# A change to a kernel

A Trainium2 kernel in raw Bass. Each change is traced through the code before it is run; then its result is given, and at the end why.

## The inputs

From the reference program:

~~~python
D_MODEL = 2048
BATCH = 1
SEQ = 256
DEPTH = 2
N_A = DEPTH // 2
N_B = DEPTH - N_A
SSM_WIDTH = D_MODEL
SSM_GROUP = 16
SSM_GROUPS = SSM_WIDTH // SSM_GROUP
SSM_STATE = 64
N_HEADS = 16
N_KV = 4
HPG = N_HEADS // N_KV
HEAD_DIM = D_MODEL // N_HEADS
ATT_WIDTH = N_HEADS * HEAD_DIM
N_BRANCH = 3
CMP_LEN = 32
CMP_STRIDE = 16
SEL_LEN = 64
SEL_TOPK = 16
WINDOW = 512
WIN_QBLOCK = 128
SEL_QCHUNK = 32
SEL_BONUS = 1e3
NEG = -1e30
EPS = 1e-6
DEPTH_2 = 1
GDN_HEADS = 8
GDN_HEAD_DIM = 128
GDN_WIDTH = GDN_HEADS * GDN_HEAD_DIM
GDN_CONV = 4
GDN_CHUNK = 64
MOBA_HEADS = 8
MOBA_HEAD_DIM = 128
MOBA_WIDTH = MOBA_HEADS * MOBA_HEAD_DIM
MOBA_BLOCK = 256
MOBA_TOPK = 3
MOBA_Q_CHUNK = 16
REL_BUCKETS = 32
REL_MAX_DIST = 2048
D_FF = ((8 * D_MODEL // 3 + 255) // 256) * 256
PROJ_SPLITS = (GDN_WIDTH,) * 4 + (GDN_HEADS,) * 2 + (MOBA_WIDTH,) * 3 + (D_MODEL,) * 2
D_PROJ = sum(PROJ_SPLITS)
RMS_EPS = 1e-6
NEG_INF = -1e30
_drawn_inputs = setup_inputs
def setup_inputs(seed=0):
    out = dict(first_inputs(seed))
    for name, value in second_inputs(seed + 1).items():
        if name != "x":
            out[name + "_2"] = value
    return out
def setup_inputs(seed=0):
    import zlib
    import numpy as np
    out = dict(_drawn_inputs(seed))
    spreads = {}
    factors = {'norm_g': 8.0,
     'mod_b': 8.0,
     'ssm_lam_re': 8.0,
     'ssm_b_glu': 8.0,
     'kv_norm_g': 8.0,
     'kv_mod_b': 8.0,
     'cmp_pe': 8.0,
     'cmp_b1': 8.0,
     'cmp_b2': 26.499,
     'q_norm_w_2': 6.084,
     'k_norm_w_2': 5.703}
    for name, (base, spread) in spreads.items():
        noise = np.random.default_rng([zlib.crc32(name.encode()), seed]).standard_normal(out[name].shape)
        drawn = base * np.exp(spread * noise) if base else spread * noise
        out[name] = __import__('jax').numpy.asarray(drawn.astype(out[name].dtype))
    for name, factor in factors.items():
        out[name] = (out[name] * factor).astype(out[name].dtype)
    return out
~~~

## The kernel

This version passes the check below. Parts that the changes do not touch are left out, as marked.

~~~python
import math
from contextlib import ExitStack
import numpy as np
import concourse.bass as bass
import concourse.mybir as mybir
F32 = mybir.dt.float32
ALU = mybir.AluOpType
ACT = mybir.ActivationFunctionType
AX_X = mybir.AxisListType.X
ds = bass.ds
P = 128
T = 256
TT = T // P
D = 2048
KD = D // P
QUARTER = KD // 4
RING = 4
SLOT_COLS = 256
SLOT = KD * SLOT_COLS
G, N, CG = 128, 64, 16
STILES = G * N // P
SBLOCKS = STILES // 4
# ... lines 23 to 32 left out
ROUND = 1.5 * 2.0 ** 23
TWO_PI = 2.0 * math.pi
TURN = float(np.nextafter(np.float32(TWO_PI), np.float32(0)))
TWO_PI_HI = 6.28125
TWO_PI_LO = TWO_PI - TWO_PI_HI
COLS = [("final_g", 16), ("mix_g", 16), ("ffn_g", 16), ("conv_w", 96), ("q_norm", 1), ("k_norm", 1), ("o_norm", 1),
        ("c", 16), ("norm_g", 32), ("mod_b", 128), ("kv_norm_g", 16), ("ssm_d", 16), ("b_glu", 16),
        ("cmp_b1", 2), ("cmp_b2", 2), ("pe", 64), ("lam_re", 64), ("lam_im", 64)]
COL = {}
for _name, _n in COLS:
    COL[_name] = (sum(n for _, n in COLS[:len(COL)]), _n)
NCOLS = sum(n for _, n in COLS)
CONSTS = [("ident", 128), ("causal", 256), ("cum", 128), ("same", 128), ("decay_neg", 128),
          ("strict", 64), ("cmp_neg", 30), ("cmp_one", 30), ("iota", 256)]
CON = {}
# ... lines 48 to 61 stand in the diff
MOD0 = 16
STEPS = 8
LATE = [("zc", 8), ("zs", 16), ("o", 8), ("gdn", 12), ("za", 4), ("qb", 4), ("kb", 4), ("vb", 4),
        ("ga", 8), ("gb", 4), ("gb2", 4), ("bra", 8), ("brb", 8), ("out2", 8)]
LRING = 3
LBASE = {n: sum(c for _, c in LATE[:k]) for k, (n, _) in enumerate(LATE)}
LCOUNT = dict(LATE)
LSLOTS = sum(c for _, c in LATE)
EARLY = sum(n for _, n in ORDER)
SPLIT = {"zc": range(8), "zs": range(16), "o": range(1, 8), "ga": range(1, 8), "gb": range(4), "gb2": range(4),
         "bra": range(1, 8), "brb": (1, 2, 3, 5, 6), "out2": range(1, 8)}
SPLITS = [(n, k) for n, _ in LATE if n in SPLIT for k in SPLIT[n]]
SPLIT_INDEX = {x: m for m, x in enumerate(SPLITS)}
ACTED = ("zc", "zs", "ga", "gb", "gb2")
ACT_BASE = {n: sum(len(SPLIT[m]) for m in ACTED[:k]) for k, n in enumerate(ACTED)}
TURNS = {n: 4 * k for k, n in enumerate(m for m in MIXED if m not in ROWS)}
def build(nc, t):
    ctx = ExitStack()
    with ctx:
        def sb(name, shape):
            return ctx.enter_context(nc.sbuf_tensor(name, shape, F32))
        def sem(name):
            return ctx.enter_context(nc.semaphore(name))
# ... lines 85 to 102 left out
        mod = sb("mod", [P, 128])
# ... lines 104 to 106 left out
        bank = [ctx.enter_context(nc.psum_tensor(f"bank{k}", [P, 512], F32)) for k in range(RING)]
# ... lines 108 to 112 left out
        def col(name, lo=0, n=None):
            o, m = COL[name]
            return cols[:, o + lo:o + lo + (m - lo if n is None else n)]
# ... lines 116 to 125 left out
        SH0, SC0, GT0, KSH, KSC, SH1, SC1, GT1 = (mod[:, 16 * k:16 * k + 16] for k in range(8))
# ... lines 127 to 131 left out
        products = sem("products")
# ... lines 133 to 138 left out
        cols_ready = sem("cols_ready")
# ... lines 140 to 149 left out
        def load(sp, n, r, src):
            dst, from_ = src
            wait_free(sp, n, r)
            sp.dma_start(dst(ring[:, n % RING, :]), from_).then_inc(weights_in[n % RING], 16)
        def stream(sp, name, src):
            steps(sp, name, lambda i, k: load(sp, BASE[name] + k, i, src(i, k)), COUNT[name])
        def mod0_slot(m):
            return (m if m < 4 else 3 * (m // 2) - 1 + m % 2), 8 * (m % 2) + m // 2
        def slice_slot(step):
            return min(4 + 3 * step, BASE["u"] - 1)
        def whole(name, k):
            return (lambda slot: slot[:, 0:SLOT]), t["t_" + name][k]
        def stream_mod0(sp):
            for m in range(2):
                n, tile = mod0_slot(m)
                load(sp, n, 0, whole("mod", tile))
            for step in range(STEPS):
                for m in (2 * step + 2, 2 * step + 3):
                    if m < MOD0:
                        n, tile = mod0_slot(m)
                        load(sp, n, 0, whole("mod", tile))
                load(sp, slice_slot(step), 0, ((lambda slot: slot[:, 0:SLOT // 2]), t["t_uk"][step]))
        U_ROOMS = [arena[:, 4096:8192], xT[:].rearrange("p j n -> p (j n)")]
        u_in = [sem(f"u_in{q}") for q in range(2)]
        u_drained = sem("u_drained")
        def sp_u_rest(sp):
            def dense_load(m):
                if m == 0:
                    sp.wait_ge(k0_ready, 1)
                elif m == 1:
                    sp.wait_ge(h_steps, STEPS)
                else:
                    sp.wait_ge(products, 4 + m - 1)
                sp.dma_start(U_ROOMS[m % 2], t["t_u"][m]).then_inc(u_in[m % 2], 16)
            def pair_load(p):
                for x, (n, r) in enumerate(mod_slots("u", p // 2, p % 2)):
                    load(sp, n, r, whole("mod", 2 * PAIRS["u"] + 2 * p + x))
            pair_load(0)
# ... lines 188 to 196 stand in the diff
                    for x, (n, r) in enumerate(mod_slots(name, i, p)):
                        load(sp, n, r, mod_src(i, 2 * PAIRS[name] + 2 * p + x))
                for p in range(2):
                    for k in (2 * p, 2 * p + 1):
                        n, r = place(name, i, k)
                        load(sp, n, r, src(i, k))
                        if k % 2 == 0:
                            rows(p)
        def tiles_of(name, count=SLOT):
            view = t["t_" + name]
            def src(i, k):
                from_ = view[k:k + 1] if isinstance(i, int) and i == 0 else view[ds(4 * i + k, 1)]
                return (lambda slot: slot[:, 0:count]), from_.rearrange("o p n -> (o p) n")
            return src
        def steps(eng, name, body, count=None):
            count = DENSE[name] if count is None else count
            if count // 4 > 1:
                with eng.Fori(0, count // 4) as i:
                    for k in range(4):
                        body(i, k)
            else:
                for k in range(count - count % 4):
                    body(0, k)
            for k in range(count - count % 4, count):
                body(0, k)
# ... lines 222 to 227 stand in the diff
        def slot_ready(pe, name, i, k):
            n, r = place(name, i, k)
            wait_landed(pe, n, r)
            wait_free(pe, n, r)
            return n % RING
        def dense(pe, name, act, kd=KD, ready=None):
            def body(i, k):
                s = slot_ready(pe, name, i, k)
                w = ring[:, s, :].rearrange("p (j n) -> p j n", n=SLOT_COLS)
                for f in range(2):
                    for j in range(kd):
                        if ready and k == 0 and f == 0 and j % ready[2] == 0:
                            pe.wait_ge(ready[0], ready[1] + j // ready[2] + 1)
                        last = nc.tensor.matmul(bank[s][:, T * f:T * f + T], w[:, j, P * f:P * f + P], act[:, j, :],
                                                start=j == 0, stop=j == kd - 1)
                last.then_inc(products, 1)
            if name not in TURNS:
                steps(pe, name, body)
                return
# ... lines 247 to 252 stand in the diff
        def pe_u_tile(step, o):
            w = ring[:, slice_slot(step) % RING, 0:SLOT // 2].rearrange("p (j n) -> p j n", j=2)
            for j in range(2):
                last = nc.tensor.matmul(bank[o // 2][:, T * (o % 2):T * (o % 2) + T], w[:, j, P * o:P * o + P],
                                        hT[:, 2 * step + j, :], start=step == 0 and j == 0 and o % 2 == 0,
                                        stop=step == STEPS - 1 and j == 1 and o % 2 == 1)
            if step == STEPS - 1 and o % 2:
                last.then_inc(products, 1)
            elif o == 7:
                last.then_inc(slot_free[slice_slot(step) % RING], 1)
        def pe_u_rest(pe):
            for m in range(4):
                pe.wait_ge(u_in[m % 2], 16 * (m // 2 + 1))
                pe.wait_ge(u_drained, m + 1)
                w = U_ROOMS[m % 2].rearrange("p (j n) -> p j n", n=SLOT_COLS)
                for f in range(2):
                    for j in range(KD):
                        last = nc.tensor.matmul(bank[m][:, T * f:T * f + T], w[:, j, P * f:P * f + P], hT[:, j, :],
                                                start=j == 0, stop=j == KD - 1)
                last.then_inc(products, 1)
                if m:
                    mod_columns(pe, "u", (m - 1) // 2, (m - 1) % 2)
        def act_u(act, first):
            for m in range(first, first + 4):
                act.wait_ge(products, m + 1)
                if m == 3:
                    act.nop().then_inc(slot_free[(BASE["u"] - 1) % RING], 1)
                act.wait_ge(params_in, 16 * N_PARAMS)
                nc.scalar.activation(u_all[:, 2 * m:2 * m + 2, :], bank[m % 4][:].rearrange("p (f n) -> p f n", f=2),
                                     ACT.Copy).then_inc(u_drained, 1)
        def dense_slot(pe, name, i, k, act, ready=None):
            s = slot_ready(pe, name, i, k)
            w = ring[:, s, :].rearrange("p (j n) -> p j n", n=SLOT_COLS)
            for f in range(2):
                for j in range(KD):
                    if ready and f == 0 and j % QUARTER == 0:
                        pe.wait_ge(ready[0], ready[1] + j // QUARTER + 1)
                    last = nc.tensor.matmul(bank[s][:, T * f:T * f + T], w[:, j, P * f:P * f + P], act[:, j, :],
                                            start=j == 0, stop=j == KD - 1)
            last.then_inc(products, 1)
        def dense_piece(s, act, first, count):
            w = ring[:, s, :].rearrange("p (j n) -> p j n", n=SLOT_COLS)
            for m in range(first, first + count):
                f, j = m // KD, m % KD
                last = nc.tensor.matmul(bank[s][:, T * f:T * f + T], w[:, j, P * f:P * f + P], act[:, j, :],
# ... lines 298 to 300 left out
        def dense_rows(pe, name, act):
            def body(i, k):
                s = slot_ready(pe, name, i, k)
                w = ring[:, s, :].rearrange("p (j n) -> p j n", n=SLOT_COLS)
                for f in range(TT):
                    for j in range(KD):
                        last = nc.tensor.matmul(bank[s][:, T * f:T * f + T], act[:, j, P * f:P * f + P], w[:, j, :],
# ... lines 308 to 312 left out
        MOD_BANK = {n: 2 + k % 2 for k, n in enumerate(TURNS)}
        MOD_AT = {n: T if n == "u" else 0 for n in TURNS}
        def mod_pair(dve, name, i, k):
            slots, acc = mod_slots(name, i, k), ACC[name]
            dve.wait_ge(acc_used, 2 * i + TURNS[name] + k + 1)
            for n, r in slots:
                wait_landed(dve, n, r)
            s0, s1 = (n % RING for n, _ in slots)
            for j in range(KD):
                at = slice(SLOT_COLS * j, SLOT_COLS * j + SLOT_COLS)
                w, a = ring[:, s0:s1 + 1:s1 - s0, at], acc[:, k % 2]
                if j == 0:
                    nc.vector.tensor_scalar(a, w, c_act[:, j:j + 1], None, ALU.mult)
                else:
                    nc.vector.scalar_tensor_tensor(a, w, c_act[:, j:j + 1], a, ALU.mult, ALU.add)
                if j < KD - 1:
                    dve.drain()
            dve.drain().then_inc(acc_ready, 1)
            for s in (s0, s1):
                nc.vector.nop().then_inc(slot_free[s], 1)
        def mod_columns(pe, name, i, k):
            def column(x, f):
                at = 512 * MOD_BANK[name] + MOD_AT[name] + 4 * k + 2 * x + f
                return aux[:, slice(8 * i + at, 8 * i + at + 1) if isinstance(i, int) else ds(8 * i + at, 1)]
            pe.wait_ge(acc_ready, 2 * i + TURNS[name] + k + 1)
            for x in range(2):
                for f in range(2):
                    last = nc.tensor.matmul(column(x, f), ACC[name][:, k % 2, x, P * f:P * f + P], ones[:, 0:1],
                                            start=True, stop=True)
            last.then_inc(acc_used, 1)
        def dve_mods(dve, name):
            with dve.Fori(0, 2) as i:
                for k in range(2):
                    mod_pair(dve, name, i, k)
            dve_mod_bias(dve, name)
        def dve_mod_bias(dve, name):
            dve.wait_ge(acc_used, TURNS[name] + 6)
            at = 4 * PAIRS[name]
            nc.vector.tensor_tensor(mod[:, at:at + 16], A(MOD_BANK[name], MOD_AT[name], 16), col("mod_b", at, 16), ALU.add)
            dve.drain()
# ... lines 353 to 372 left out
        def drain_to(act, name, dst, func=ACT.Copy, scale=1.0):
            def body(i, k):
                s = product_ready(act, name, i, k)
                at = slice(2 * k, 2 * k + 2) if isinstance(i, int) else ds(8 * i + 2 * k, 2)
                nc.scalar.activation(dst[:, at, :], bank[s][:].rearrange("p (f n) -> p f n", f=2), func,
                                     scale=scale).then_inc(slot_free[s], 1)
            steps(act, name, body)
        def wait_drained(eng, name):
            n = BASE[name] + COUNT[name] - 1
# ... lines 382 to 396 left out
        def pool_squares(pool, name):
# ... lines 398 to 404 left out
            def body(i, k):
                pool.wait_ge(sq_ready, 4 * i + first + k + 1)
                for n, room in enumerate(rooms):
# ... lines 408 to 420 left out
        def act_residual(act, name, dst, k):
            first, sq, sq_gain = SQUARES[name]
            o = COL["final_g"][0]
            def body(i, k):
                s = product_ready(act, name, i, k)
                at = ds(8 * i + 2 * k, 2)
                to, from_ = dst[:, at, :], bank[s][:].rearrange("p (f n) -> p f n", f=2)
                if name == "out":
                    to = to.rearrange("p f (c s) -> p f s c", s=2)
                    from_ = bank[s][:].rearrange("p (f s c) -> p f s c", f=2, s=2)
# ... lines 431 to 564 left out
        def dve_residual(dve, name, out, gate):
            def body(i, k):
                if name in TURNS and k % 2 == 0:
                    mod_pair(dve, name, i, k // 2)
# ... lines 569 to 581 left out
            if name in TURNS:
                dve_mod_bias(dve, name)
# ... lines 584 to 606 left out
        def late_bank(n):
            return bank[2 * (n % 2)], bank[2 * (n % 2) + 1]
        def late_half(name):
            return 4 if name in ("bra", "brb") else 8
        def late_load(sp, name, k, count=SLOT):
# ... lines 612 to 617 left out
        def late_stream(sp, name, first=0, last=None):
# ... lines 619 to 796 left out
                             (cmp_b2r, t["cmp_b2v"].to_broadcast([NCMP, P])),
                             (gdn_rows[:], t["gdn_rows"].to_broadcast([P, 16]))):
                sp.dma_start(dst, src).then_inc(params_in, 16)
        def act_start(act):
            for k in range(RING):
                act.nop().then_inc(slot_free[k], 1)
            act.wait_ge(cols_in, 48)
            nc.scalar.activation(c_act[:], col("c"), ACT.Silu).then_inc(c_ready, 1)
        def dve_start(dve):
            nc.vector.memset(ones[:], 1.0)
            nc.vector.memset(eps[:], EPS)
            dve.wait_ge(x_in, 32)
            nc.vector.reduce_sum(sel[:], ident.rearrange("p (a b) -> p a b", b=32)[:, :, 0], AX_X).then_inc(sel_ready, 1)
            dve.drain().then_inc(x_ready, 1)
        ROW_STAGE = [W[:, SLOT_COLS * k:SLOT_COLS * k + SLOT_COLS] for k in range(2)]
        FIRST_TURNED = 3
        MOD_ROWS = A(0, 0, T)
        h_steps = sem("h_steps")
        def pe_mod0(pe):
            pe.nop().then_inc(acc_used, 2)
            pe.wait_ge(c_ready, 1)
            pe.wait_ge(sel_ready, 1)
            def columns(m):
                n, tile = mod0_slot(m)
                wait_free(pe, n + RING, 0)
                mod_row_columns(ROW_STAGE[m % 2], A(1, 2 * tile, 2))
            def rows(m):
                n, _ = mod0_slot(m)
                wait_landed(pe, n, 0)
                if m == 0:
                    pe.wait_ge(std_ready, 1)
                else:
                    wait_free(pe, mod0_slot(m - 1)[0] + RING, 0)
                if m // 2 - 1 > FIRST_TURNED or m == 2 * FIRST_TURNED + 3:
                    pe.wait_ge(bT_kept, 2 * (m - 2 * FIRST_TURNED - 2))
                mod_rows(n, MOD_ROWS)
# ... lines 833 to 852 left out
            pe.wait_ge(bT_kept, SBLOCKS)
# ... lines 854 to 862 left out
        def dve_norm0(dve, step):
# ... lines 864 to 866 left out
            nc.vector.tensor_tensor(SH0[:, at], A(1, first, 2), col("mod_b", first, 2), ALU.add)
            nc.vector.tensor_tensor(SC0[:, at], A(1, 16 + first, 2), col("mod_b", 16 + first, 2), ALU.add)
            dve.drain()
            nc.vector.scalar_tensor_tensor(gain[:, at], SC0[:, at], 1.0, col("norm_g", first, 2), ALU.add, ALU.mult)
# ... lines 871 to 880 left out
        u_all, z_all = tiles(B(0)), tiles(B(1))
# ... lines 882 to 926 left out
        def dve_ssm_params(dve):
            lr, li = col("lam_re"), col("lam_im")
# ... lines 929 to 1008 left out
        def pe_transposed(pe, b):
# ... lines 1010 to 1021 left out
            if b == SBLOCKS - 1:
# ... lines 1023 to 1034 left out
        def both(x):
            return x.rearrange("p (k o n) -> p k o n", k=4, o=1).to_broadcast([P, 4, 2, P])
        def act_trig(act, b):
            act.wait_ge(frac_ready, b + 1)
            if b > 1:
                act.wait_ge(turned, b - 1)
                act.wait_ge(z_sined, b - 1)
            nc.scalar.activation(NSIN[b % 2], PH, ACT.Sin, scale=-TURN)
            nc.scalar.activation(COS[b % 2], PH, ACT.Sin, scale=TURN / 2)
            act.drain()
            nc.scalar.activation(COS[b % 2], COS[b % 2], ACT.Square)
            act.drain()
            nc.scalar.activation(COS[b % 2], COS[b % 2], ACT.Copy, scale=-2.0, bias=1.0).then_inc(trig_ready, 1)
        def z_place(b):
            m = b // 2
# ... lines 1050 to 1056 stand in the diff
            def finish(b):
                act.wait_ge(ysum_ready, b + 1)
                nc.scalar.activation(u_all[:, b, :], u_all[:, b, :], ACT.Gelu_apprx_tanh).then_inc(y_kept, 1)
            for b in range(SBLOCKS):
                if b + 1 < SBLOCKS:
                    act_trig(act, b + 1)
                if b:
                    finish(b - 1)
                if b % 2:
                    i, k, n, m, row, turn = z_place(b)
                    s = product_ready(act, "z", i, k)
                    nc.scalar.copy(z_all[:, 2 * m:2 * m + 2, :],
                                   bank[s][:].rearrange("p (f n) -> p f n", f=2)).then_inc(slot_free[s], 1)
                    act.wait_ge(rows_ready_m, MOD0 + m + 1)
                    act.wait_ge(cols_ready, MOD0 + m)
                    nc.scalar.copy(rstd[:], z_rows[:, 0:SLOT_COLS]).then_inc(slot_free[row % RING], 1)
            finish(SBLOCKS - 1)
            act.drain()
            nc.scalar.activation(B(1), B(1), ACT.Silu).then_inc(z_kept, 1)
        def pe_ssm(pe):
            def inputs(b):
                pe.wait_ge(bu_used, b + 1)
                for r in range(2):
                    for s in range(2):
                        for k in range(4):
                            rows = slice(32 * k, 32 * k + 32)
                            at = P * (2 * s + r)
                            last = nc.tensor.matmul(A(k, P * r, P), BT[rows, b, at:at + P], u_all[rows, b, P * s:P * s + P],
                                                    start=s == 0, stop=s == 1)
                last.then_inc(bu_ready, 1)
            def outputs(b):
                pe.wait_ge(turned, b + 1)
# ... lines 1089 to 1095 stand in the diff
                    nc.tensor.matmul(y[rows, 0:P], K0[rows, 32 * b:32 * b + 32], u_all[rows, b, 0:P], start=True, stop=False)
                for m, (c, z, r) in enumerate(((CA_RE, zc, 0), (CA_RE, zs, 1), (CA_IM, zs, 0), (CA_IM, zc, 1))):
                    for k in range(4):
                        rows, at = slice(32 * k, 32 * k + 32), 32 * (4 * b + k)
                        nc.tensor.matmul(y[rows, 1:P], c[:, at:at + 32], z[:, k, r, 0:P - 1], start=False, stop=m == 3)
                for m, (c, z, r) in enumerate(((C_RE, zc, 0), (C_RE, zs, 1), (C_IM, zs, 0), (C_IM, zc, 1))):
                    for k in range(4):
                        rows, at = slice(32 * k, 32 * k + 32), 32 * (4 * b + k)
                        last = nc.tensor.matmul(y[rows, P:2 * P], c[:, at:at + 32], z[:, k, r, :], start=m == 0, stop=m == 3)
                last.then_inc(y_ready, 1)
            pe.wait_ge(u_drained, 8)
            inputs(0)
# ... lines 1108 to 1114 stand in the diff
                    slot_ready(pe, "z", i, k)
                dense_piece(n % RING, hT, KD * (b % 2), KD)
                if b % 2 == 0:
                    if m:
                        old, old_turn = row_place(m - 1)
                        wait_free(pe, old + RING, old_turn)
                        mod_row_columns(rstd[:], z_rows[:, 256 + 2 * m - 2:256 + 2 * m])
# ... lines 1122 to 1130 stand in the diff
        def dve_turns(dve, b):
            dve.wait_ge(turns_ready, b + 1)
            nc.vector.tensor_scalar(ROUNDED, PH, ROUND, ROUND, ALU.add, ALU.subtract).then_inc(rounded, 1)
        def dve_ssm(dve):
# ... lines 1135 to 1141 stand in the diff
                z, ms, zc = planes(Z[b % 2]), planes(MS), planes(ZC)
                w = aux[:].rearrange("p (k x n) -> p k x n", k=4, x=4)[:, :, 0:2, :]
                co, si = COS[b % 2], NSIN[b % 2]
                dve.wait_ge(trig_ready, b + 1)
                dve.wait_ge(bu_ready, b + 1)
                dve.wait_ge(frac_ready, min(b + 2, SBLOCKS))
                v.tensor_tensor(ms, w, both(si), ALU.mult)
                if b > 1:
                    dve.wait_ge(z_sined, b - 1)
                v.tensor_tensor(z, w, both(co), ALU.mult).then_inc(bu_used, 1)
                dve.drain()
                v.tensor_tensor(z[:, :, 0, :], z[:, :, 0, :], ms[:, :, 1, :], ALU.subtract)
                v.tensor_tensor(z[:, :, 1, :], z[:, :, 1, :], ms[:, :, 0, :], ALU.add)
                dve.drain()
                for k in range(4):
                    m = mag2[:, 4 * b + k:4 * b + k + 1].to_broadcast([P, P])
                    for r in range(2):
                        v.tensor_tensor_scan(z[:, k, r, :], m, z[:, k, r, :], 0.0, ALU.mult, ALU.add)
                if b + 2 < SBLOCKS:
                    dve_turns(dve, b + 2)
                dve.drain()
                if b:
                    finish(b - 1)
                co3 = co.rearrange("p (k n) -> p k n", k=4)
                v.tensor_tensor(zc[:, :, 0, :], z[:, :, 0, :], co3, ALU.mult)
                v.scalar_tensor_tensor(zc[:, :, 1, :], z[:, :, 1, :], -1.0, co3, ALU.mult, ALU.mult)
                dve.drain().then_inc(turned, 1)
            finish(SBLOCKS - 1)
        def dve_z_bias(dve):
            dve.wait_ge(cols_ready, MOD0 + 8)
            at = 4 * PAIRS["z"]
            nc.vector.tensor_tensor(mod[:, at:at + 16], z_rows[:, 256:272], col("mod_b", at, 16), ALU.add)
            dve.drain()
        def pool_ssm(pool):
            g = nc.gpsimd
            def turns_of(b):
                if b:
                    pool.wait_ge(trig_ready, b)
                f = turns[:, 4 * b:4 * b + 4].rearrange("p (a o) -> p a o", o=1).to_broadcast([P, 4, P])
                even = cst("iota").rearrange("p (o c s) -> p o s c", o=1, s=2)[:, :, 0, :].to_broadcast([P, 4, P])
                g.tensor_tensor(PH.rearrange("p (k n) -> p k n", k=4), f, even, ALU.mult)
                pool.drain().then_inc(turns_ready, 1)
                pool.wait_ge(rounded, b + 1)
                g.tensor_tensor(PH, PH, ROUNDED, ALU.subtract).then_inc(frac_ready, 1)
            pool.wait_ge(angle_ready, 1)
            pool.wait_ge(x_in, 32)
            pool.wait_ge(h_ready, 4)
            for b in range(2):
                turns_of(b)
            for b in range(SBLOCKS):
                if b + 2 < SBLOCKS:
                    turns_of(b + 2)
                pool.wait_ge(turned, b + 1)
                if b:
                    pool.wait_ge(y_ready, b)
                g.tensor_tensor(planes(ZS), planes(Z[b % 2]), both(NSIN[b % 2]), ALU.mult)
                pool.drain().then_inc(z_sined, 1)
        def act_glu(act):
            s_all = tiles(B(2))
            def body(i, k):
                s = product_ready(act, "glu", i, k)
                for f in range(2):
                    at = 2 * k + f
                    o = COL["b_glu"][0] + at
                    last = nc.scalar.activation(s_all[:, ds(8 * i + at, 1), :].rearrange("p a n -> p (a n)"),
                                                bank[s][:, T * f:T * f + T], ACT.Sigmoid,
                                                bias=cols[:, ds(8 * i + o, 1)])
# ... lines 1209 to 1217 stand in the diff
                n, r = place("glu", s // 4, s % 4)
                dve.wait_ge(slot_free[n % RING], r + n // RING + 2)
                nc.vector.tensor_tensor(B(2, 512 * s, 512), B(2, 512 * s, 512), B(1, 512 * s, 512),
                                        ALU.mult).then_inc(glu_ready, 1)
            dve_mod_bias(dve, "glu")
        def pool_glu(pool):
            pool.wait_ge(y_kept, SBLOCKS)
            pool.wait_ge(z_kept, 1)
            nc.gpsimd.tensor_tensor(B(1), B(1), B(0), ALU.mult).then_inc(yz_ready, 1)
        KC, VC, KS, KW = (B(4, 1024 * k, 1024) for k in range(4))
        v_row = E[:].rearrange("p (b t n) -> p b t n", b=2, t=TT)
        cmp_in = [[B(5, 2048 * k + 1024 * h, 1024) for h in range(2)] for k in range(2)]
        q_all = tiles(B(0))
        zn = arena[:, 4096:4 * 4096].rearrange("p (j n) -> p j n", n=T)
        hid = W[:, 0:120].rearrange("p (k n) -> p k n", k=2)
        kcT = W[:, 128:188]
# ... lines 1234 to 1262 left out
        def dve_norm1(dve):
            dve_rstd(dve, 1)
            dve_modulated(dve, tiles(B(0)), col("kv_norm_g"), KSC, KSH)
            dve_mods(dve, "kv")
            dve_modulated(dve, hT[:], col("norm_g", 16, 16), SC1, SH1)
        def act_kv(act):
            drain_to(act, "kv", tiles(B(4)))
            def body(i, k):
                s = product_ready(act, "kvrow", i, k)
                nc.scalar.copy(v_row[:, k // 2, :, SLOT_COLS * (k % 2):SLOT_COLS * (k % 2) + SLOT_COLS],
                               bank[s][:].rearrange("p (t n) -> p t n", t=TT)).then_inc(slot_free[s], 1)
            steps(act, "kvrow", body)
        def dve_cmp_in(dve):
            wait_drained(dve, "kv")
            for k, src in ((0, KC), (1, VC)):
                for h in range(2):
                    pe_ = col("pe", 32 * k + 16 * h, 16)
# ... lines 1280 to 1282 left out
        def pe_cmp(pe):
            pe.wait_ge(cmp_ready, 1)
            for k in range(2):
                s = slot_ready(pe, "cmp", 0, k)
                for l in range(CMP_LEN):
                    x = cmp_in[k][l // 16].rearrange("p (h a l) -> p h a l", h=KV, l=16)
                    x = x[:, :, l // 16:l // 16 + NCMP, l % 16]
                    last = nc.tensor.matmul(bank[s][:, 0:60].rearrange("p (h a) -> p h a", h=KV),
# ... lines 1291 to 1298 left out
        def act_cmp(act):
            for k in range(2):
                s = product_ready(act, "cmp", 0, k)
                nc.scalar.activation(hid[:, k, :], bank[s][:, 0:60], ACT.Gelu_apprx_tanh,
                                     bias=col("cmp_b1", k, 1)).then_inc(hid_act, 1)
# ... lines 1304 to 1306 left out
            nc.scalar.activation(kcT, A(1, 0, 60), ACT.Identity, bias=col("cmp_b2", 0, 1)).then_inc(kc_kept, 1)
# ... lines 1308 to 1363 left out
        def reached(g, k, steps_):
            done = FILL0
            for u, pair in enumerate(FILLS[g]):
                for place_, count in enumerate(pair):
# ... lines 1368 to 1375 left out
        def act_attend(act):
# ... lines 1377 to 1386 left out
            for g in range(KV):
# ... lines 1388 to 1392 left out
                for u, (b, f) in enumerate(UNITS):
# ... lines 1394 to 1432 left out
        def pe_attend(pe):
            pe.wait_ge(kc_kept, 1)
            late_split(pe, "zs", 0, h_quarters, zc_halves, (ZC_H, ZC_H3))
            for g in range(KV):
# ... lines 1437 to 1457 left out
                for u, (b, f) in enumerate(UNITS):
# ... lines 1459 to 1488 left out
        def dve_attend(dve):
# ... lines 1490 to 1498 left out
            for g in range(KV):
# ... lines 1500 to 1533 left out
                for u, (b, f) in enumerate(UNITS):
# ... lines 1535 to 1618 left out
        def dve_final0(dve):
# ... lines 1620 to 1636 left out
            dve_modulated(dve, xT[:], col("final_g"), None, None, signal=False)
# ... lines 1638 to 1688 left out
        def dve_conv(dve, it):
# ... lines 1690 to 1693 left out
            cw = col("conv_w").rearrange("p (j k) -> p j k", k=4)
# ... lines 1695 to 1897 left out
        def act_scan(act):
            def body(h):
# ... lines 1900 to 1908 left out
                for m, x in enumerate((ebeta, edec, beta)):
# ... lines 1910 to 2054 left out
        def dve_norms(dve):
            v = nc.vector
            v.tensor_scalar(q_scaled, col("q_norm"), SCALE, None, ALU.mult)
# ... lines 2058 to 2065 left out
            for s in range(2):
# ... lines 2067 to 2074 left out
                v.scalar_tensor_tensor(r, r, (q_scaled, col("k_norm"))[s], aux[:], ALU.mult, ALU.mult).then_inc(norm_used, 1)
# ... lines 2076 to 2079 left out
            v.scalar_tensor_tensor(x, x, col("o_norm"), aux[:], ALU.mult, ALU.mult).then_inc(norm_used, 1)
# ... lines 2081 to 2146 left out
        def act_moba(act):
            for u, (g, f) in enumerate(MB):
# ... lines 2149 to 2157 left out
        def pe_moba(pe):
# ... lines 2159 to 2161 left out
            for u, (g, f) in enumerate(MB):
# ... lines 2163 to 2185 left out
        def dve_moba(dve):
            v = nc.vector
            for u, (g, f) in enumerate(MB):
# ... lines 2189 to 2255 left out
        HALF = KD // 2
# ... lines 2257 to 2288 left out
        def sp_ffn(sp):
            def load(n, from_, half=HALF):
                sp.dma_start(ffn_slot[n % FRING][:, 0:4 * half * P], from_).then_inc(f_in[n % FRING], 16)
            gu, down = t["t_gu"], t["t_down"]
            for n in range(FRING):
                sp.wait_ge(late_done, LSLOTS - LRING + n + 1)
                load(n, gu[n])
            with sp.Fori(0, LOOPS_GU - 1) as i:
                for r in range(6):
                    sp.wait_ge(f_done, 6 * i + r + 1)
                    load(FRING + r, gu[ds(6 * i + FRING + r, 1)].rearrange("o p n -> (o p) n"))
            for n in range(FRING + 6 * (LOOPS_GU - 1), GU):
                sp.wait_ge(f_done, n - FRING + 1)
                load(n, gu[n])
            with sp.Fori(0, LOOPS_DOWN) as i:
                for r in range(6):
# ... lines 2305 to 2307 left out
                    load(GU + r, down[ds(2 * i + r // 3, 1), :, at].rearrange("o p n -> (o p) n"), half)
        def pe_products(n, pair, half, x, halves, begins=True, ends=True):
            w, (s1, s2, s3, s4), (x1, x2, x3, x4) = weights(n, half), sums(n, half), halves
            first, second = bank[2 * pair], bank[2 * pair + 1]
            for out, group in ((first, ((w[:, 0, 0], x[0][0]), (w[:, 1, 0], x[1][0]), (s2, x2))),
                               (second, ((s1, x1), (s3, x3), (s4, x[1][1]), (w[:, 1, 1], x4)))):
                for q, (a, b) in enumerate(group):
# ... lines 2315 to 2320 left out
        def pe_ffn(pe):
            for n in range(PLAIN):
# ... lines 2323 to 2325 left out
                last = pe_behind("out2", w, bank[2 * n]) if n else pe_ahead(pe, "out2", w, bank[2 * n])
# ... lines 2327 to 2346 left out
        def act_keep(act, pair, firsts, done):
            loop_wait(act, f_first, firsts)
            nc.scalar.copy(f_keep[pair][:, 0:P], bank[2 * pair][:, 0:P]).then_inc(f_kept, 1)
            loop_wait(act, f_done, done)
            nc.scalar.copy(f_keep[pair][:, P:2 * P], bank[2 * pair + 1][:, 0:P]).then_inc(f_kept, 1)
# ... lines 2352 to 2385 left out
        def dve_joined(dve, pair, dst, kept):
            v = nc.vector
            c1, c5 = f_keep[pair][:, 0:P], f_keep[pair][:, P:2 * P]
            first, second = bank[2 * pair], bank[2 * pair + 1]
# ... lines 2390 to 2413 left out
        def dve_ffn(dve):
# ... lines 2415 to 2419 left out
            nc.vector.tensor_tensor(hid_tiles[:, 0:2, :], bank[0][:].rearrange("p (f n) -> p f n", f=2), rep(rstd[:], 2), ALU.mult)
# ... lines 2421 to 2423 left out
            nc.vector.tensor_tensor(f_up.rearrange("p (f n) -> p f n", f=2), bank[2][:].rearrange("p (f n) -> p f n", f=2),
# ... lines 2425 to 2438 left out
                if r % 3 == 2:
                    dve_joined(dve, m, f_gate, 4 * i + 2 * (GU - PLAIN + m + 1))
                    at = slice(4 * i + 2 * m, 4 * i + 2 * m + 2) if isinstance(i, int) else ds(4 * i + 2 * m, 2)
                    nc.vector.tensor_tensor(xT[:, at, :], xT[:, at, :], f_gate.rearrange("p (f n) -> p f n", f=2), ALU.add)
                    dve.drain().then_inc(x_ready, 1)
            with dve.Fori(0, LOOPS_DOWN - 1) as i:
                for r in range(6):
                    down(i, r)
            for r in range(6):
                down(LOOPS_DOWN - 1, r, r < 5)
        block = ctx.enter_context(nc.Block())
        @block.sync
        def _(sp):
            sp_start(sp)
            mod_tiles = tiles_of("mod")
# ... lines 2454 to 2461 stand in the diff
            for name in ("out", "kv"):
                stream_mixed(sp, name, tiles_of(name), mod_tiles)
            stream(sp, "kvrow", tiles_of("kvrow"))
            stream(sp, "cmp", tiles_of("cmp"))
            stream_mixed(sp, "q", tiles_of("q"), mod_tiles)
            for name in ("zc", "zs", "o", "gdn", "za"):
                late_stream(sp, name)
            sp_solve(sp)
            for name in ("qb", "kb"):
                late_stream(sp, name)
            sp_rel(sp)
            late_stream(sp, "vb")
            late_stream(sp, "ga", 0, 2)
            sp_solved(sp)
            sp_rel_out(sp)
            late_stream(sp, "ga", 2)
            late_stream(sp, "gb", 0, 3)
            sp_bias(sp)
            late_stream(sp, "gb", 3)
            for name in ("gb2", "bra", "brb", "out2"):
                late_stream(sp, name)
            sp_ffn(sp)
            for q in range(4):
                at = slice(QUARTER * q, QUARTER * q + QUARTER)
                sp.wait_ge(x_ready, 1 + 3 * 8 + QUARTER // 2 * (q + 1))
                sp.dma_start(t["out"][:, at, :], xT[:, at, :]).then_inc(stored, 16)
            sp.wait_ge(stored, 16 * 4)
        @block.tensor
        def _(pe):
            pe_mean_square(pe, B(2))
            pe_mod0(pe)
            pe_u_rest(pe)
            pe_ssm(pe)
            pe.wait_ge(y_kept, SBLOCKS)
            dense(pe, "glu", u_all)
            pe_residual(pe, "out", tiles(B(2)), (glu_ready, 0, 2))
            dense(pe, "kv", tiles(B(0)), ready=(h_ready, 4, QUARTER))
            dense_rows(pe, "kvrow", tiles(B(0)))
            pe_cmp(pe)
            dense(pe, "q", hT, ready=(h_ready, 8, QUARTER))
            pe_gates(pe)
            for s in range(LCOUNT["zc"]):
                late_split(pe, "zc", s, h_quarters, zc_halves, (ZC_H, ZC_H3))
                if s == 0:
                    pe_gates_fold(pe)
            pe_attend(pe)
            pe_late_residual(pe, "o", tiles(B(1)), o_halves, O_H)
            for s in range(LCOUNT["gdn"]):
                if s < AHEAD:
                    pe_gdn_ahead(pe, s)
                else:
                    late_plain(pe, "gdn", s, hT)
# ... lines 2514 to 2625 left out
            pool_ssm(pool)
            pool_glu(pool)
            pool_squares(pool, "out")
            pool_attend(pool)
            pool_squares(pool, "o")
            pool_squares(pool, "out2")
        @block.vector
        def _(dve):
            dve_start(dve)
            dve_ssm_params(dve)
            dve.wait_ge(c_ready, 1)
            dve_ssm_matrices(dve)
            for step in range(3, STEPS):
                dve_norm0(dve, step)
            nc.vector.nop().then_inc(h_ready, 4)
# ... lines 2641 to 2647 stand in the diff
            dve_residual(dve, "out", tiles(B(3)), GT0)
            dve_norm1(dve)
            dve_cmp_in(dve)
            dve_cmp(dve)
            dve_mods(dve, "q")
            dve_zc(dve)
            dve_attend(dve)
            nc.vector.tensor_tensor(gain[:], col("final_g"), col("mix_g"), ALU.mult)
            dve_late_residual(dve, "o", tiles(B(1)), o_halves, tiles(B(2)), GT1, gain)
            dve_final0(dve)
            dve_fold_beta(dve)
            dve_conv(dve, 0)
            dve_beta(dve)
            dve_conv(dve, 1)
            dve_beta_sums(dve)
# ... lines 2663 to 2678 left out
            dve_late_residual(dve, "out2", tiles(B(0)), o_halves, tiles(B(2)), None, col("ffn_g"))
# ... lines 2680 to 2708 left out
def ring_tiles(x, w_qg, w_in, kv):
# ... lines 2710 to 2715 left out
    return {
        "mod": cut(np.concatenate([x["mod_w"][0], x["kv_mod_w"], x["mod_w"][1]], 1)),
        "uk": x["ssm_w_in"][0][:, 0:D // 2].reshape(STEPS, 2, P, D // 2).transpose(0, 2, 1, 3).reshape(STEPS, P, -1),
        "u": cut(x["ssm_w_in"][0][:, D // 2:D]), "z": cut(x["ssm_w_in"][0][:, D:2 * D]),
        "glu": cut(x["ssm_w_glu"][0]), "out": cut(x["ssm_w_out"][0]),
        "kv": cut(kv[:, 0:D]), "kvrow": part(kv, D, "kvrow"),
# ... lines 2722 to 2731 left out
def lay_out(x):
# ... lines 2733 to 2737 left out
    packed = {
        "c": feat(x["c"]), "norm_g": feat(x["norm_g"]),
        "mod_b": feat(np.concatenate([x["mod_b"][0], x["kv_mod_b"], x["mod_b"][1]])),
        "kv_norm_g": feat(x["kv_norm_g"]), "ssm_d": feat(x["ssm_d"]), "b_glu": feat(x["ssm_b_glu"]),
# ... lines 2742 to 2750 left out
    kv = x["w_kv"].reshape(D, 6, 512)[:, [0, 1, 2, 4, 3, 5]].reshape(D, 3072)
# ... lines 2752 to 2770 left out
    out |= {"t_" + n: w for n, w in ring_tiles(x, w_qg, w_in, kv).items()}
# ... lines 2772 to 2778 left out
def kernel(**inputs):
# ... lines 2780 to 2782 left out
    arrays = lay_out(inputs)
# ... lines 2784 to 2787 left out
~~~

## The check

Each version is built for the chip and then run in the instruction-level simulator with its race detector on. The run must end, and the outputs must be finite and agree with the reference within bounds. A version can fail by a data race, a semaphore race, a deadlock, NaN or inf, wrong values, a read of memory that it has not written, or a refusal by the build. The simulator fills memory that was never written with NaN and refuses most reads of bytes that still belong to an earlier tile.

## Change 1, to the kernel above

~~~diff
--- before.py
+++ after.py
@@ -48,14 +48,14 @@
 for _name, _n in CONSTS:
     CON[_name] = (sum(n for _, n in CONSTS[:len(CON)]), _n)
 NCON = sum(n for _, n in CONSTS)
-ORDER = [("mod0", 24), ("u", 8), ("z", 16), ("glu", 16), ("out", 16), ("kv", 16), ("kvrow", 4),
+ORDER = [("mod0", 24), ("u", 6), ("z", 16), ("gt", 2), ("glu", 16), ("out", 16), ("kv", 16), ("kvrow", 4),
          ("cmp", 2), ("q", 16)]
 BASE = {}
 for _name, _n in ORDER:
     BASE[_name] = sum(n for _, n in ORDER[:len(BASE)])
 COUNT = dict(ORDER)
 MIXED = ("u", "z", "glu", "out", "kv", "q")
-DENSE = {n: 0 if n == "mod0" else 8 if n == "u" else c // 2 if n in MIXED else c for n, c in ORDER}
+DENSE = {n: 0 if n in ("mod0", "gt") else 8 if n == "u" else c // 2 if n in MIXED else c for n, c in ORDER}
 PBASE = {n: sum(DENSE[m] for m, _ in ORDER[:k]) for k, (n, _) in enumerate(ORDER)}
 PAIRS = {"mod0": 0} | {n: 8 + 4 * k for k, n in enumerate(MIXED)}
 ROWS = ("mod0", "z")
@@ -188,9 +188,12 @@
             dense_load(0)
             dense_load(1)
             pair_load(1)
-            for p in (2, 3):
-                dense_load(p)
-                pair_load(p)
+            dense_load(2)
+            pair_load(2)
+            dense_load(3)
+        def sp_u_last(sp):
+            for x, (n, r) in enumerate(mod_slots("u", 1, 1)):
+                load(sp, n, r, whole("mod", 2 * PAIRS["u"] + 6 + x))
         def stream_mixed(sp, name, src, mod_src):
             with sp.Fori(0, COUNT[name] // 8) as i:
                 def rows(p):
@@ -222,6 +225,8 @@
         def place(name, i, k):
             return (BASE[name] + 4 * (k // 2) + 3 * (k % 2), 2 * i) if name in MIXED else (BASE[name] + k, i)
         def mod_slots(name, i, k):
+            if name == "u" and (i, k) == (1, 1):
+                return [(BASE["gt"] + x, 0) for x in range(2)]
             if name == "u":
                 return [(BASE[name] + 2 * k + x, i) for x in range(2)]
             return [(BASE[name] + 4 * k + (2 - x if name == "q" else 1 + x), 2 * i) for x in range(2)]
@@ -247,6 +252,8 @@
             pairs = DENSE[name] // 2
             for m in range(DENSE[name]):
                 body(m // 4, m % 4)
+                if (name, m) == ("glu", 0):
+                    mod_columns(pe, "u", 1, 1)
                 if m % 2 == 0 and m:
                     mod_columns(pe, name, (m // 2 - 1) // 2, (m // 2 - 1) % 2)
             mod_columns(pe, name, (pairs - 1) // 2, (pairs - 1) % 2)
@@ -1050,7 +1057,7 @@
             i, k = m // 4, m % 4
             n, r = place("z", i, k)
             return i, k, n, m, *row_place(m)
-        z_rows = bank[1][:]
+        z_rows = bank[0][:]
         def row_place(m):
             return BASE["z"] + 4 * (m % 4 // 2) + 1 + m % 2, 2 * (m // 4)
         def act_ssm(act):
@@ -1089,7 +1096,7 @@
                 pe.wait_ge(z_sined, b + 1)
                 if b:
                     pe.wait_ge(ysum_ready, b)
-                y = bank[2][:, 0:T]
+                y = bank[3][:, 0:T]
                 zc, zs = planes(ZC), planes(ZS)
                 for k in range(4):
                     rows = slice(32 * k, 32 * k + 32)
@@ -1108,7 +1115,7 @@
             for b in range(SBLOCKS):
                 if b:
                     outputs(b - 1)
-                if b and b + 1 < SBLOCKS:
+                if b + 1 < SBLOCKS:
                     inputs(b + 1)
                 i, k, n, m, row, turn = z_place(b)
                 if b % 2 == 0:
@@ -1122,9 +1129,6 @@
                     wait_landed(pe, row, turn)
                     wait_free(pe, row, turn)
                     mod_rows(row, z_rows[:, 0:SLOT_COLS])
-                if b == 0:
-                    mod_columns(pe, "u", 1, 1)
-                    inputs(1)
             outputs(SBLOCKS - 1)
             wait_free(pe, row + RING, turn)
             mod_row_columns(rstd[:], z_rows[:, 256 + 14:256 + 16])
@@ -1135,7 +1139,7 @@
             v = nc.vector
             def finish(b):
                 dve.wait_ge(y_ready, b + 1)
-                v.scalar_tensor_tensor(u_all[:, b, :], u_all[:, b, :], col("ssm_d", b, 1), bank[2][:, 0:T],
+                v.scalar_tensor_tensor(u_all[:, b, :], u_all[:, b, :], col("ssm_d", b, 1), bank[3][:, 0:T],
                                        ALU.mult, ALU.add).then_inc(ysum_ready, 1)
             dve_turns(dve, 1)
             for b in range(SBLOCKS):
@@ -1209,9 +1213,12 @@
                 last.then_inc(slot_free[s], 1)
             steps(act, "glu", body)
         def dve_glu(dve):
+            mod_pair(dve, "u", 1, 1)
             for s in range(DENSE["glu"]):
                 if s % 2 == 0:
                     mod_pair(dve, "glu", s // 4, s // 2 % 2)
+                if s == 2:
+                    dve_mod_bias(dve, "u")
                 if s == 0:
                     dve_z_bias(dve)
                     dve.wait_ge(yz_ready, 1)
@@ -2454,8 +2461,9 @@
             stream_mod0(sp)
             sp_params(sp)
             sp_u_rest(sp)
-            for name in ("z", "glu"):
-                stream_mixed(sp, name, tiles_of(name), mod_tiles)
+            stream_mixed(sp, "z", tiles_of("z"), mod_tiles)
+            sp_u_last(sp)
+            stream_mixed(sp, "glu", tiles_of("glu"), mod_tiles)
             sp.wait_ge(y_kept, SBLOCKS)
             sp.dma_start(w_gate[:].rearrange("p j n -> p (j n)"), t["w_gate"]).then_inc(x_again, 16)
             sp.dma_start(xT[:], t["xT"]).then_inc(x_again, 16)
@@ -2641,7 +2649,8 @@
             dve_k0(dve)
             nc.vector.nop().then_inc(bu_used, 1)
             dve_turns(dve, 0)
-            dve_mods(dve, "u")
+            for p in range(3):
+                mod_pair(dve, "u", p // 2, p % 2)
             dve_ssm(dve)
             dve_glu(dve)
             dve.wait_ge(x_again, 32)
~~~

### Trace

1. Hunks in order.
- `ORDER`: "u" goes from 8 to 6 ring places, and "gt" with 2 places comes after "z". `DENSE["gt"]` is 0.
- `sp_u_rest` loads pairs 0 to 2 only. The new `sp_u_last` loads pair 3.
- `mod_slots("u", 1, 1)` returns the gt places.
- The turned `dense` calls `mod_columns(pe, "u", 1, 1)` after glu body 0.
- `z_rows` moves from `bank[1]` to `bank[0]`.
- `y` moves from `bank[2]` to `bank[3]`, in `outputs` and in `finish`.
- `inputs(b + 1)` also runs at b = 0. The old b = 0 block goes.
- `dve_glu` begins with `mod_pair(dve, "u", 1, 1)` and runs the u bias at s = 2.
- The SP queue runs z, `sp_u_last`, glu. The vector queue runs only three u pairs before `dve_ssm`.

2. Ring numbers. `BASE`: mod0 0, u 24, z 30, gt 46, glu 48. The sum to glu is 24+6+16+2 = 48, the old 24+8+16, so glu and everything after it keep their places. u pairs: (0,0) has 24, 25; (0,1) has 26, 27; (1,0) has 24, 25 at turn 1, that is 28, 29; (1,1) has 46, 47. The runs 24..29, 30..45, 46..47 and 48.. neither overlap nor leave a gap. `s0:s1 + 1:s1 - s0` for 46, 47 is 2:4:1, which is legal.

3. Banks during the SSM phase. `place("z", i, k)` gives 30, 33, 34, 37, so the dense z banks are 2, 1, 2, 1. `row_place` gives 31, 32, 35, 36, so row slots are 3, 0, 3, 0. Dense z holds banks 1 and 2, y holds 3 and z_rows holds 0. Does u output still sit in bank 0 or 3? `pe.wait_ge(u_drained, 8)` comes first, so all eight u drains are complete. Within the SSM phase the banks are disjoint.

4. Does `inputs(1)` at b = 0 hang? It waits `bu_used` 2. One comes from the vector nop. The other comes from `dve_ssm` b = 0, whose printed waits are `trig_ready` 1, `bu_ready` 1 (from `inputs(0)`, already issued) and `frac_ready` 2. None needs a z product. The three u pairs before it need `acc_used` 1, 2 and 3; `pe_mod0` gives 2, and pair (0,0)'s columns in `pe_u_rest` at m = 1 give the third. There is no cycle.

5. Counts for the late u pair. `mod_pair("u",1,1)` waits `acc_used` 2+0+1+1 = 4, which is 2 plus pairs (0,0) and (0,1). `mod_columns` waits `acc_ready` 4, which is this pair. glu pair (0,0) waits `acc_used` 5, reached after u (1,0). glu pair (0,1), at s = 2, waits 6, which needs u (1,1)'s columns, issued after glu body 0. `dve_mod_bias("u")` then waits 6. On PE, body 0 needs slot 48 only, so the chain moves. Where `ACC["u"]` lies is left out, so whether it shares bytes with something live at glu time cannot be decided here.

6. Do the u columns survive the SSM phase? They lie at aux bank 2, columns 256 to 271. `inputs` writes `A(k, P * r, P)`, columns 0 to 255 of each aux bank. `start` clears bits, not data, as the Trainium skill's PSUM page states. glu's columns go to aux bank 3, because `MOD_BANK` alternates 2, 3. The product, GT0, is first used in `dve_residual("out")`, after `dve_glu`. This place holds.

7. Is z_rows still dead when bank 0 gets its next writer? Its last reader is `dve_z_bias`: `nc.vector.tensor_tensor(mod[:, at:at + 16], z_rows[:, 256:272], ...)`, now bank 0 columns 256 to 271. It runs in `dve_glu` at s = 0, after two whole `mod_pair` calls. Bank 0's next writer is glu: `place("glu", 0, 0)` is 48, 48 % 4 = 0, so body (0,0) writes `bank[0][:, 0:256]` and then `bank[0][:, 256:512]`. With the old `bank[1]`, glu's dense places 48, 51, 52, 55 (banks 0, 3, 0, 3) missed it. The overlap is new.

8. What holds glu body (0,0) back? After the last `mod_row_columns`, PE runs `pe.wait_ge(y_kept, SBLOCKS)`, then `slot_ready`, that is `wait_landed` and `wait_free` for place 48. `y_kept` comes from ScalarE after `ysum_ready`, which the vector engine raises in `finish(SBLOCKS - 1)`, before `dve_glu` starts. Could `slot_free[0]` come from the z bias? Slot 0's previous tenant is 44 = 36 + 8, row m = 7, released by ScalarE's `nc.scalar.copy(rstd[:], z_rows[:, 0:SLOT_COLS]).then_inc(slot_free[row % RING], 1)`, which precedes even the final columns. `dve_z_bias` itself increments nothing. Its wait, `cols_ready` MOD0 + 8, orders it after PE's column write but not before PE's glu write.

9. Does the load order save it indirectly? SP loads 46, 47, then 48, then rows 49, 50. Place 48 needs no release by `mod_pair("u",1,1)`, as that frees slots 2 and 3. Place 50 reuses slot 2 and so waits for that pair. The z bias comes after glu pair (0,0), which needs 49 and 50 landed. So 48 is loaded before the vector engine can get there. PE's glu body 0 needs only `y_kept` and 48, whereas the vector engine must first do two pairs of sixteen passes each with a drain between passes. The write is unordered with the read and most likely comes first, so the bias would read glu sums as z columns. If they meet in time, it is PE writing and VectorE reading one bank and quadrant, the collision that the Trainium skill's PSUM page describes.

10. Remaining places. y in bank 3: glu's place 51 also writes bank 3, but `y_kept` SBLOCKS follows the last `ysum_ready`, so that reader is done. ScalarE's rows copy out of bank 0 is ahead of the last columns, through PE's `wait_free(pe, row + RING, turn)`. Those two close; the z bias read does not.

11. Weighing. The ring counts and the printed waits give no hang. The certain fault is bank 0: `dve_z_bias` reads columns 256 to 271 with nothing ordering it against glu body (0,0) on PE. The missing order holds on every schedule. Wrong KSH values would also follow, but the race detector should report the access pair first. The forecast is a data race on PSUM bank 0.

Verdict before the run: it fails with a data race (chance of passing: 4 in 100).

### Result

The version failed with a data race.

~~~text
PsumBankConflict: PSUM bank conflict (core 0): DVE READ(bank0) and the earlier PE WRITE(bank0) both use PSUM bank 0, partitions 0-31, and nothing orders them: the earlier instruction is PE instruction #2028 and engine DVE is only synchronized with PE instructions through #1996.
Prior Instruction I-3176 :  PE Matmult out=[dt.float32@bank0_set+256:[[512, 128], [1, 256]]] in=[dt.float32@arena_set+3840:[[24576, 128], [1, 256]], dt.float32@ring_set+3968:[[16384, 128], [1, 128]]] start_tensor_calc=False stop_tensor_calc=True tile_size=(128, 128) tile_position=(0, 0)  update:S[products]++1
Current Instruction I-14240 : DVE TensorTensor wait:S[cols_ready]>=24 out=[dt.float32@mod_set+48:[[128, 128], [1, 16]]] in=[dt.float32@bank0_set+256:[[512, 128], [1, 16]], dt.float32@cols_set+243:[[567, 128], [1, 16]]] op=AluOpType.add 
~~~

## Trying a fix

Steps 7 to 9 found it: DVE I-14240 is `dve_z_bias` reading bank 0 from column 256; PE I-3176 is the second half of glu body 0. A repair can put the bias before a DVE signal and make PE wait for it before that body; `acc_ready` 4 serves.

~~~diff
--- before.py
+++ after.py
@@ -252,7 +252,7 @@
             pairs = DENSE[name] // 2
             for m in range(DENSE[name]):
-                body(m // 4, m % 4)
                 if (name, m) == ("glu", 0):
                     mod_columns(pe, "u", 1, 1)
+                body(m // 4, m % 4)
                 if m % 2 == 0 and m:
                     mod_columns(pe, name, (m // 2 - 1) // 2, (m // 2 - 1) % 2)
@@ -1214,4 +1214,5 @@
             steps(act, "glu", body)
         def dve_glu(dve):
+            dve_z_bias(dve)
             mod_pair(dve, "u", 1, 1)
             for s in range(DENSE["glu"]):
@@ -1221,5 +1222,4 @@
                     dve_mod_bias(dve, "u")
                 if s == 0:
-                    dve_z_bias(dve)
                     dve.wait_ge(yz_ready, 1)
                 n, r = place("glu", s // 4, s % 4)
~~~

The bias now precedes the `acc_ready` 4 increment, and `mod_columns` waits for that count before glu body 0 writes bank 0. The late pair needs only places 46 and 47 and `acc_used` 4, none of which needs a glu product, so no cycle arises. Semaphore totals stay the same. The remaining risk is a hidden second fault, such as the left-out place of `ACC["u"]` or a later semaphore race. Chance of passing: 83 in 100.

The patched version passed the check.

The run confirms that the order through `acc_ready` clears the report; it was not a chip run. It does not show where `ACC["u"]` lies. The patch adds more order than needed: glu body 0 loses its overlap with the late u pair. An increment on the bias read, with the bias kept first in `dve_glu` and the count awaited before `dense(pe, "glu", u_all)`, would be narrower. The try's argument against a cycle leaves out one wait: the vector queue now waits for `cols_ready`, `MOD0 + 8`, ahead of the late pair. That count comes from PE's columns before glu, so it closes no cycle either.

## Why change 1 failed

The rule comes from the message and the Trainium skill's PSUM page: two engines that use one bank and quadrant need an order, at whatever columns. Before the change it was the choice of `bank[1]` that protected the read, for glu's dense products never write there. The fault is real on a chip too (not run): an early glu write makes the bias read glu sums, and an overlap in time raises `PSUM_COLLISION`.

The trace in hindsight. The trace's forecast was right, by the cause the message names. Steps 7 and 8 decided it, and they hold, as does the finding of step 9 that the write is unordered with the read. The race does not need step 9's inference "So 48 is loaded before the vector engine can get there".

Step 5 left the place of `ACC["u"]` open because its lines are left out. The failing run does not settle it. The patched version keeps the late u pair, with its columns now ahead of glu body 0, and passed, so the simulator found no clash in that order; no chip run shows it. Step 9's "most likely comes first" was a guess about time, and the message lists the PE write as the earlier instruction.

To carry over. When a change moves a PSUM buffer to another bank, find the last access to it and that bank's next access by another engine, and check that the later access waits on an increment made by the earlier one, or by a later engine instruction or drain on the earlier one's engine (a bare nop is not a completion signal). The same holds between the new bank's earlier users and the moved buffer. A wait on another engine's progress covers the read only if that progress itself waited for it, as `y_kept` does for the read of `y` in `finish` but not for the z bias.
